# A change to a kernel

A Trainium2 kernel in Tile. Each change is traced through the code before it is run; then its result is given, and at the end why.

## The inputs

From the reference program:

~~~python
D_MODEL = 1024
BATCH = 1
SEQ = 1024
DEPTH = 1
A_HEADS = 8
A_HEAD_DIM = 64
A_QK = A_HEADS * 2 * A_HEAD_DIM
A_V = A_HEADS * 2 * A_HEAD_DIM
Q_BLOCK = 128
M_HEADS = 4
M_INNER = D_MODEL
M_HEAD_DIM = M_INNER // M_HEADS
CONV_WIDTH = 4
CHUNK = 64
NUM_BUCKETS = 32
MAX_DISTANCE = 128
D_FF = 4 * D_MODEL
N_IN = 2 * A_QK + A_V + 4 * M_INNER + 2 * M_HEADS + 2 * D_MODEL
EPS = 1e-6
kernel_name = "hybrid_diffattn_mlstm_gated_block"
_drawn_inputs = setup_inputs
def setup_inputs(seed: int = 0) -> dict:
    key = jax.random.key(seed)
    ks = jax.random.split(key, 24)
    nrm = lambda k, shape, sc: jax.random.normal(k, shape, jnp.float32) * sc
    gain = lambda k, shape: 1.0 + 0.02 * jax.random.normal(k, shape, jnp.float32)
    return {
        "x": nrm(ks[0], (BATCH, SEQ, D_MODEL), 1.0),
        "c": nrm(ks[1], (BATCH, D_MODEL), 1.0),
        "w_ada": nrm(ks[2], (DEPTH, D_MODEL, 6 * D_MODEL), 0.5 * D_MODEL ** -0.5),
        "b_ada": nrm(ks[3], (DEPTH, 6 * D_MODEL), 0.02),
        "norm_mix_g": gain(ks[4], (DEPTH, D_MODEL)),
        "norm_ffn_g": gain(ks[5], (DEPTH, D_MODEL)),
        "w_in": nrm(ks[6], (DEPTH, D_MODEL, N_IN), D_MODEL ** -0.5),
        "b_igate": nrm(ks[7], (DEPTH, M_HEADS), 0.1),
        "b_fgate": jnp.linspace(3.0, 6.0, M_HEADS, dtype=jnp.float32)[None, :] + nrm(ks[8], (DEPTH, M_HEADS), 0.1),
        "qn_g": gain(ks[9], (DEPTH, A_HEAD_DIM)),
        "kn_g": gain(ks[10], (DEPTH, A_HEAD_DIM)),
        "lam_qk": nrm(ks[11], (DEPTH, 4, A_HEAD_DIM), 0.1),
        "subln_g": gain(ks[12], (DEPTH, 2 * A_HEAD_DIM)),
        "rel_table": nrm(ks[13], (NUM_BUCKETS, A_HEADS), 0.5),
        "conv_w": nrm(ks[14], (DEPTH, CONV_WIDTH, 2 * M_INNER), CONV_WIDTH ** -0.5),
        "conv_b": nrm(ks[15], (DEPTH, 2 * M_INNER), 0.02),
        "mhn_g": gain(ks[16], (DEPTH, M_HEAD_DIM)),
        "w_a": nrm(ks[17], (DEPTH, A_V, D_MODEL), A_V ** -0.5),
        "w_m": nrm(ks[18], (DEPTH, M_INNER, D_MODEL), M_INNER ** -0.5),
        "w_out": nrm(ks[19], (DEPTH, D_MODEL, D_MODEL), D_MODEL ** -0.5),
        "w_ff1": nrm(ks[20], (DEPTH, D_MODEL, D_FF), D_MODEL ** -0.5),
        "w_ff2": nrm(ks[21], (DEPTH, D_FF, D_MODEL), D_FF ** -0.5),
    }
def setup_inputs(seed=0):
    import zlib
    import numpy as np
    out = dict(_drawn_inputs(seed))
    spreads = {}
    factors = {'norm_mix_g': 8.0,
     'norm_ffn_g': 6.206,
     'b_igate': 64.0,
     'qn_g': 8.0,
     'kn_g': 8.0,
     'lam_qk': 6.873,
     'subln_g': 32.024,
     'rel_table': 2.852,
     'conv_b': 64.0,
     'mhn_g': 34.288}
    for name, (base, spread) in spreads.items():
        noise = np.random.default_rng([zlib.crc32(name.encode()), seed]).standard_normal(out[name].shape)
        drawn = base * np.exp(spread * noise) if base else spread * noise
        out[name] = __import__('jax').numpy.asarray(drawn.astype(out[name].dtype))
    for name, factor in factors.items():
        out[name] = (out[name] * factor).astype(out[name].dtype)
    return out
~~~

## The kernel

This version passes the check below. Parts that the changes do not touch are left out, as marked.

~~~python
import math
from contextlib import ExitStack
import concourse.bass as bass
import concourse.tile as tile
from concourse import mybir
from concourse._compat import with_exitstack
F32 = mybir.dt.float32
F32R = mybir.dt.float32r
BF16 = mybir.dt.bfloat16
AF = mybir.ActivationFunctionType
ALU = mybir.AluOpType
AX = mybir.AxisListType
PSUM = bass.MemoryType.PSUM
DRAM = bass.MemoryType.DRAM
P = 128
S = 1024
D = 1024
NT = S // P
KT = D // P
AH = 8
MH = 4
DFF = 4096
# ... lines 23 to 37 left out
):
    nc = tc.nc
    x2 = x[0]
    out2 = out[0]
    cp = ctx.enter_context(tc.tile_pool(name="cp", bufs=1))
    dp = ctx.enter_context(tc.tile_pool(name="dp", bufs=1, space=DRAM))
    wp = ctx.enter_context(tc.tile_pool(name="wp", bufs=2))
    xp = ctx.enter_context(tc.tile_pool(name="xp", bufs=4))
    sp = ctx.enter_context(tc.tile_pool(name="sp", bufs=1))
    pp = ctx.enter_context(tc.tile_pool(name="pp", bufs=1, space=PSUM))
    BUFS = {"v": 4, "r": 8, "e": 4, "u": 2, "b": 2, "f": 5, "m": 4}
    def wt(tag, shape, name, dt=F32):
        return sp.tile(shape, dt, name=name, tag=tag, bufs=BUFS[tag])
    def bank(tag, name):
        return pp.tile([P, 512], F32, name=name, tag=tag, bufs={"mm": 2, "pa": 3, "pb": 3}[tag])
# ... lines 53 to 57 left out
    xn_d = dp.tile([S, D], F32, name="xn_d")
# ... lines 59 to 67 left out
    class Params:
        def __init__(self, name, n):
            self.n, self.r = n, 0
            self.rows = wt("u", [n, P], name + "r")
            self.cols = cp.tile([P, n], F32, name=name)
        def add(self, src, n):
            r = self.r
            pin(nc.sync.dma_start(self.rows[r:r + n, 0:src.shape[-1]], src))
            self.r += n
            return self.cols[:, r:r + n]
        def turn(self):
            tp = bank("pb", "tp")
# ... lines 80 to 90 left out
    shf = cp.tile([P, 2, KT], F32, name="shf")
    gsf = cp.tile([P, KT], F32, name="gsf")
# ... lines 93 to 97 left out
    at = cp.tile([P, 3, 2, MH], F32, name="at")
    dec = cp.tile([P, 2, MH], F32, name="dec")
    turn = [0]
    def split_lo(dst, src, hi, pool=None):
        if pool is None:
            turn[0] += 1
            pool = turn[0] % 2
        return (nc.gpsimd if pool else nc.vector).tensor_tensor(dst, src, hi.bitcast(F32), op=ALU.subtract)
    def load_w(parts, n, pool=None, factor=None):
        hi = wp.tile([P, 2048], F32R, name="w_hi", tag="wh")
        lo = wp.tile([P, 2048], F32R, name="w_lo", tag="wl")
        for q, (src, sel) in enumerate(parts):
            st = wp.tile([P, 1024], F32, name="w_st", tag="ws", bufs=2)
            m = src.shape[1]
            nc.sync.dma_start(st.rearrange("p (n c) -> p n c", n=m), src)
            sv = st.rearrange("p (n c) -> p n c", n=m)
            if factor is not None:
                nc.vector.tensor_tensor(sv, sv, factor(q), op=ALU.mult)
            hv, lv = (sel(t.rearrange("p (n c) -> p n c", n=n)) for t in (hi, lo))
            nc.scalar.activation(hv, sv, AF.Copy)
            split_lo(lv, sv, hv, pool)
        return tuple(t.rearrange("p (n c) -> p n c", n=n) for t in (hi, lo))
    def rows_of(n):
        return [(lambda v, q=q: v[:, q * n // 2:(q + 1) * n // 2, :]) for q in range(2)]
    def load_cols(w, c0, pool=None, factor=None):
        src = w[:, c0:c0 + 256].rearrange("(k p) c -> p k c", p=P)
        return load_w([(f(src), f) for f in rows_of(KT)], KT, pool, factor)
    def mm3(o, ah, al, bh, bl, first, last):
        nc.tensor.matmul(o, lhsT=ah, rhs=bh, start=first, stop=False)
        nc.tensor.matmul(o, lhsT=ah, rhs=bl, start=False, stop=False)
        nc.tensor.matmul(o, lhsT=al, rhs=bh, start=False, stop=last)
    class ActX:
        def __init__(self, name):
            self.t = [[xp.tile([P, 4, S], F32R, name=f"{name}{r}{i}", tag="x") for i in range(2)] for r in range(2)]
        def at(self, k, t0, n):
            return tuple(self.t[r][k // 4][:, k % 4, t0:t0 + n] for r in range(2))
    class ActY:
        def __init__(self, name):
            self.h = [wt("r", [P, S], f"{name}h{k}", F32R) for k in range(8)]
            self.l = [wt("v" if k < 4 else "e", [P, S], f"{name}l{k}", F32R) for k in range(8)]
        def at(self, k, t0, n):
            return self.h[k][:, t0:t0 + n], self.l[k][:, t0:t0 + n]
# ... lines 140 to 151 left out
    def proj_tok(a, w, o, j):
        for k in range(KT):
            ah, al = a.at(k, j * P, P)
            mm3(o, ah, al, w[0][:, k, :], w[1][:, k, :], k == 0, k == KT - 1)
    def proj_feat(a, w, o, c0, t0, n=512):
        for k in range(KT):
            bh, bl = a.at(k, t0, n)
            mm3(o, w[0][:, k, c0:c0 + P], w[1][:, k, c0:c0 + P], bh, bl, k == 0, k == KT - 1)
    def feat_steps(a, get_w, c0, t0, tag, out):
        box = []
        def step(q):
            if not q:
                box.append(bank(tag, "ps"))
            w = get_w()
            for k in range(q * KT // 2, (q + 1) * KT // 2):
                bh, bl = a.at(k, t0, 512)
                mm3(box[0], w[0][:, k, c0:c0 + P], w[1][:, k, c0:c0 + P], bh, bl, k == 0, k == KT - 1)
            if q == 2 - 1:
                out(box[0])
        return [lambda q=q: step(q) for q in range(2)]
    def tok_steps(a, get_w, j, tag, out):
        box = []
        def step(t, q):
            if not box:
                box.append(bank(tag, "ps"))
            w = get_w()
            for k in range(q * KT // 1, (q + 1) * KT // 1):
                ah, al = a.at(k, (j + t) * P, P)
                mm3(box[0][:, t * 256:(t + 1) * 256], ah, al, w[0][:, k, :], w[1][:, k, :], k == 0, k == KT - 1)
            if t and q == 1 - 1:
                out(box[0])
        return [lambda t=t, q=q: step(t, q) for t in range(2) for q in range(1)]
    def once(load):
        box = []
        def get():
            if not box:
                box.append(load())
            return box[0]
        return get
    def rsqrt(dst, src, n, scale):
        nc.vector.tensor_scalar(dst, src, scale, EPS, op0=ALU.mult, op1=ALU.add)
        nc.gpsimd.tensor_tensor(dst, dst, nhalf[:, 0:n], op=ALU.pow)
    def rsqrt_newton(dst, src, n, scale):
        nt = cp.tile([P, 2, 16], F32, name="nt", tag="nt", bufs=2)
        aa, tt = nt[:, 0, 0:n], nt[:, 1, 0:n]
        nc.vector.tensor_scalar(aa, src, scale, EPS, op0=ALU.mult, op1=ALU.add)
        nc.scalar.activation(dst, aa, AF.Ln)
        nc.scalar.activation(dst, dst, AF.Exp, scale=-0.5)
        nc.vector.tensor_tensor(tt, dst, dst, op=ALU.mult)
        nc.vector.scalar_tensor_tensor(tt, tt, -0.5, aa, op0=ALU.mult, op1=ALU.mult)
        nc.vector.scalar_tensor_tensor(dst, tt, 1.5, dst, op0=ALU.add, op1=ALU.mult)
    def run(steps):
        for f in steps:
            f()
    def weave(main, filler):
        done = 0
        for i, f in enumerate(main):
            f()
            want = (i + 1) * len(filler) // len(main)
            run(filler[done:want])
            done = want
# ... lines 213 to 222 left out
    xs, tps = {}, {}
    def x_square(j):
        xt = xs[j] = wt("v", [P, D], "xt")
        nc.sync.dma_start(xt, x2[j * P:(j + 1) * P, :])
        jk = wt("f", [P, D], "jk", BF16)
        pin(nc.scalar.activation(jk, xt, AF.Square, accum_out=ssx[:, j:j + 1]))
# ... lines 229 to 232 left out
    def x_turn(j):
        xt = xs.pop(j)
# ... lines 235 to 239 left out
        for q, tp in enumerate(tps.pop(j)):
# ... lines 241 to 243 left out
    def load_mod(q, j):
        wa = wt("e", [P, 2, 512], "wa")
        src = w_ada[0, j * P:(j + 1) * P, 0:2048].rearrange("p (s c) -> p s c", s=2)
# ... lines 247 to 261 left out
    def modulate(q):
# ... lines 263 to 275 left out
        def step(n):
            m, k = n // 2, n % 2 * 2
            v = xT[q][m][:, k:k + 2, :]
            for i in range(2):
                kk = q * 4 + k + i
                vi, g, b = v[:, i, :], gsc[:, kk:kk + 1], shg[:, 0, kk:kk + 1]
                if q:
                    pin(nc.vector.tensor_scalar(vi, vi, g, b, op0=ALU.mult, op1=ALU.add))
                else:
                    pin(nc.scalar.activation(vi, vi, AF.Identity, bias=b, scale=g))
            hh, hl = (hT.t[r][q][:, k:k + 2, m * 256:(m + 1) * 256] for r in range(2))
            pin(nc.scalar.activation(hh, v, AF.Copy))
            run(rest[-1:])
            rest.append(lambda: pin(split_lo(hl, v, hh, n % 2 > 0)))
            if n == 7:
                run(rest[-1:])
        return [lambda n=n: step(n) for n in range(8)]
    gb = cp.tile([P, 8], F32, name="gb")
    def first_unit(mos, wgs):
# ... lines 295 to 297 left out
        def half(q, js=range(NT)):
            ks = range(q * 4, q * 4 + 4)
            for j in js:
# ... lines 301 to 310 left out
                if j % 4 == 3:
                    for k in ks:
                        b = hT.at(k, (j // 4) * 512, 512)
                        nc.tensor.matmul(
                            gps[j // 4][0:16, :], lhsT=wgs[:, k, :], rhs=b[0], start=k == 0, stop=False,
                            skip_group_check=True,
                        )
                        nc.tensor.matmul(
                            gps[j // 4][0:8, :], lhsT=wgs[:, k, 0:8], rhs=b[1], start=False, stop=k == KT - 1,
                            skip_group_check=True,
# ... lines 321 to 327 left out
    def ml_gates(gps):
# ... lines 329 to 332 left out
        tp = bank("pa", "tp")
# ... lines 334 to 351 left out
        for q in range(2):
            tp = bank("pb", "tp")
# ... lines 354 to 369 left out
        tp = bank("pb", "tp")
# ... lines 371 to 382 left out
        cs, tot, end = ll[:, 0], ll[:, 1], ll[:, 2]
        nc.vector.tensor_tensor(cold, cold, cs, op=ALU.subtract)
# ... lines 385 to 397 left out
    def ada_unit(u):
        c0 = 2048 + u * 256
        box = []
        def gather():
            ac = cp.tile([P, 256], F32, name="ac", tag="ac", bufs=1)
            box.append(ac)
            src = w_ada[0][:, c0:c0 + 256].rearrange("(k p) c -> p k c", p=P)
            for q in range(2):
                st = wp.tile([P, 1024], F32, name="w_st", tag="ws", bufs=2)
# ... lines 407 to 416 left out
        def total():
            ac = box[0]
# ... lines 419 to 426 left out
            else:
# ... lines 428 to 431 left out
                s0 = (u - 4) * 2
# ... lines 433 to 437 left out
    def gate_unit(i):
        dst = (sga_d, sgm_d)[i // 4]
# ... lines 440 to 446 left out
            feat_steps(hT, get_w, t * P, t0, "mm", lambda ps, t=t, t0=t0: out(ps, t, t0))
            for t in range(2) for t0 in (0, 512)
        ), [])
    def ml_v(h, vts):
        w = []
        def step(jj):
            if not w:
                w.append(next_w())
            ps = bank("mm", "vps")
            for t in range(2):
                proj_tok(hT, w[0], ps[:, t * 256:(t + 1) * 256], jj * 2 + t)
            vt = wt("v", [P, 2, 2, 258], "vt", F32R)
            psv = ps.rearrange("p (t d) -> p t d", t=2)
            nc.scalar.activation(vt[:, :, 0, 0:256], psv, AF.Copy)
            nc.vector.tensor_tensor(vt[:, :, 1, 0:256], psv, vt[:, :, 0, 0:256].bitcast(F32), op=ALU.subtract)
            nc.gpsimd.memset(vt[:, :, 0, 256:258].bitcast(F32), 1.0)
            nc.gpsimd.memset(vt[:, :, 1, 256:258].bitcast(F32), 0.0)
            vts.append(vt)
# ... lines 465 to 467 left out
        return sum((tok_steps(hT, get_w, 2 * jj, "mm", lambda ps: mos.append(out_gate(ps))) for jj in range(4)), [])
    def ml_qk(h, qk, kcs):
        w = {}
        def step(i, t):
            scl = (0.5, 0.5 / 16.0)[i]
            if i not in w:
                w[i] = next_w()
            ch = i * 8 + h * 2 + t
            u = wt("u", [P, S + 3], "u")
            nc.gpsimd.memset(u[:, 0:3], 0.0)
            for t0 in (0, 512):
                ps = bank("mm", "ups")
                proj_feat(hT, w[i], ps, t * P, t0)
                nc.scalar.copy(u[:, 3 + t0:3 + t0 + 512], ps)
            ac = wt("b", [P, S], "cv")
            nc.vector.tensor_scalar(
                ac, u[:, 0:S], cvw[:, 0, ch:ch + 1], cvb[:, ch:ch + 1], op0=ALU.mult, op1=ALU.add
            )
            for j in range(1, 4):
                nc.vector.scalar_tensor_tensor(
                    ac, u[:, j:j + S], cvw[:, j, ch:ch + 1], ac, op0=ALU.mult, op1=ALU.add
                )
            sg = wt("e", [P, S], "sl")
            nc.scalar.activation(sg, ac, AF.Tanh, scale=0.5)
            nc.vector.scalar_tensor_tensor(ac, sg, 1.0, ac, op0=ALU.add, op1=ALU.mult)
            qh = wt("r", [P, S], "qk_h", F32R)
            ql = wt("r", [P, S], "qk_l", F32R)
            nc.scalar.activation(qh, ac, AF.Copy, scale=scl)
            nc.vector.scalar_tensor_tensor(ql, ac, scl, qh.bitcast(F32), op0=ALU.mult, op1=ALU.subtract)
            qk.append((qh, ql))
            if i == 1:
                kcs.append(ac)
        return [lambda i=i, t=t: step(i, t) for i in range(2) for t in range(2)]
    def ml_core(h, qk, kcs, vts, mos):
        state = {}
        def weights(g):
# ... lines 504 to 519 left out
            st = bank("pa", "st")
# ... lines 521 to 543 left out
        def keys(g):
            tp = bank("pb", "tp")
# ... lines 546 to 579 left out
        def inter(g):
            ch = state.pop(("ch", g))
            it = state["it", g] = wt("f", [P, 2, 258], "it")
            for tt in range(2):
                ts_ = slice(g * 256 + tt * P, g * 256 + (tt + 1) * P)
# ... lines 585 to 609 left out
        def finish(g):
# ... lines 611 to 615 left out
            tp = bank("pa", "tp")
# ... lines 617 to 627 left out
        def step(f, g):
            return lambda: f(g)
# ... lines 630 to 639 left out
        return steps, [step(finish, 3)]
    def at_start():
        tc.keep_in_program_order(nc.scalar.preload_act_table_set("natural_log_exp_and_others"))
        nc.vector.scalar_tensor_tensor(gsf, shf[:, 1, :], 1.0, gffn, op0=ALU.add, op1=ALU.mult)
# ... lines 644 to 647 left out
        lsum = cp.tile([P, 2], F32, name="lsum")
        nc.vector.tensor_reduce(lsum, lv[:, :, 0, :], axis=AX.X, op=ALU.add)
        nc.scalar.activation(lsum, lsum, AF.Exp)
        nc.vector.tensor_tensor(nlam, lsum[:, 1:2], lsum[:, 0:1], op=ALU.subtract)
        nc.vector.tensor_scalar(nlam, nlam, -LAM_INIT, None, op0=ALU.add)
        nc.vector.tensor_scalar(subg, subg, 1.0 - LAM_INIT, None, op0=ALU.mult)
        relt = cp.tile([32, AH], F32, name="relt")
        nc.sync.dma_start(relt, rel_table)
        hot = wt("b", [32, S], "hot")
        nc.sync.dma_start(hot, k_hot)
        ub = wt("b", [AH, S], "ub")
        for q in range(2):
            bp = bank("pb", "bp")
            nc.tensor.matmul(bp[0:AH, :], lhsT=relt, rhs=hot[:, q * 512:(q + 1) * 512], start=True, stop=True)
            nc.scalar.mul(ub[:, q * 512:(q + 1) * 512], bp[0:AH, :], 8.0)
# ... lines 663 to 665 left out
        nc.sync.dma_start(ub_d[:, P - 1:S + P - 1], ub)
    def at_qk(h, hd):
        get_w = once(next_w)
        hd["raw"] = {}
        def out(ps, hf, jj):
            if jj == 0:
                hd["raw"][hf] = wt("u", [P, 4, 256], "raw")
            nc.scalar.copy(hd["raw"][hf][:, jj * 2:jj * 2 + 2, :], ps.rearrange("p (t c) -> p t c", t=2))
        return sum((
            tok_steps(hT, get_w, hf * 4 + jj * 2, "mm", lambda ps, hf=hf, jj=jj: out(ps, hf, jj))
            for hf in range(2) for jj in range(2)
        ), [])
    def at_v(h, vts):
        w = []
        def step(jj):
            if not w:
                w.append(next_w())
            ps = bank("mm", "vps")
            for t in range(2):
                proj_tok(hT, w[0], ps[:, t * 256:(t + 1) * 256], jj * 2 + t)
            vt = wt("v", [P, 4, 2, P], "va", F32R)
            psv = ps.rearrange("p (a d) -> p a d", a=4)
            nc.scalar.activation(vt[:, :, 0, :], psv, AF.Copy)
            nc.vector.tensor_tensor(vt[:, :, 1, :], psv, vt[:, :, 0, :].bitcast(F32), op=ALU.subtract)
            vts.append(vt)
        return [lambda jj=jj: step(jj) for jj in range(4)]
    def at_prep(h, hd):
        hd["q"] = {}
        def norm(hf):
            if hf == 0:
                hd["k"] = [wt("r", [P, S], "kb", F32R) for _ in range(2)]
                bs = hd["bs"] = wt("b", [P, S], "bs")
                nc.sync.dma_start(
                    bs, bass.AP(tensor=ub_d.tensor, offset=ub_d.offset + h * (S + P), ap=[[1, P], [1, S]])
                )
            raw = hd["raw"][hf]
            sq = wt("e", [P, 4, 256], "sq")
            nc.scalar.activation(sq, raw, AF.Square)
            rr = cp.tile([P, 16], F32, name="rr", tag="rr", bufs=2)
            nc.vector.tensor_reduce(rr, sq.rearrange("p t (g d) -> p (t g) d", d=64), axis=AX.X, op=ALU.add)
            rsqrt_newton(rr, rr, 16, 1.0 / 64)
            rv = raw.rearrange("p t (g d) -> p (t g) d", d=64)
            nc.vector.tensor_tensor(rv, rv, rr.unsqueeze(2).to_broadcast([P, 16, 64]), op=ALU.mult)
        def turn_(hf, i):
            if i == 0:
                hd["q"][hf] = [wt("r", [P, 2, 512], "qe", F32R) for _ in range(2)]
            qe, kb = hd["q"][hf], hd["k"]
            ts_ = slice(hf * 512, hf * 512 + 512)
            tp = bank("pb", "tp")
            for t in range(4):
                nc.tensor.transpose(tp[:, t * P:(t + 1) * P], hd["raw"][hf][:, t, i * P:(i + 1) * P], ident)
            for e in range(2):
                pr = slice(e * 64, e * 64 + 64)
                po = slice(64 - e * 64, 128 - e * 64)
                if i == 0:
                    hi, lo = qe[e][pr, 0, :], qe[e][pr, 1, :]
                else:
                    hi, lo = kb[e][pr, ts_], kb[e][po, ts_]
                nc.scalar.activation(hi, tp[pr, :], AF.Copy, scale=qg[pr, i:i + 1])
                nc.vector.scalar_tensor_tensor(
                    lo, tp[pr, :], qg[pr, i:i + 1], hi.bitcast(F32), op0=ALU.mult, op1=ALU.subtract
# ... lines 727 to 733 left out
    def at_core(h, hd, vts):
        state = {}
        def soft(qi):
            hf, q4 = qi // 4, qi % 4
            n = (qi + 1) * P
            mneg = cp.tile([P, 4], F32, name="mneg", tag="mneg", bufs=3)
            ssum = cp.tile([P, 4], F32, name="ssum", tag="ssum", bufs=3)
            es = []
            for e in range(2):
                ee = wt("e", [P, S], "ee")
                step = 512 if n % 512 in (0, 256, 384) or n < 512 else n // 2
                for c0 in range(0, n, step):
                    w = min(step, n - c0)
                    lg = bank("pa", "lg")
                    for r in range(2):
                        nc.tensor.matmul(
                            lg[:, 0:max(256, w)], lhsT=hd["q"][hf][e][:, r, q4 * P:(q4 + 1) * P],
                            rhs=hd["k"][e][:, c0:c0 + max(256, w)], start=r == 0, stop=r == 1,
                        )
                    first = 3.0e38 if c0 == 0 else mneg[:, 2 + e:3 + e]
                    last = mneg[:, e:e + 1] if c0 + w >= n else mneg[:, 2 + e:3 + e]
                    nc.vector.tensor_tensor_reduce(
                        ee[:, c0:c0 + w], lg[:, 0:w], hd["bs"][:, n - c0 - w:n - c0][:, ::-1], -0.125, first,
                        ALU.add, ALU.min, last,
                    )
                nc.scalar.activation(
                    ee[:, 0:n], ee[:, 0:n], AF.Exp, bias=mneg[:, e:e + 1], scale=-1.0, accum_out=ssum[:, e:e + 1]
                )
                es.append(ee)
# ... lines 763 to 770 left out
        def turn_p(qi):
            pe = state[qi][0]
            state["pt", qi] = []
            for g in range((qi + 4) // 4):
                nb = min(4, qi + 1 - g * 4)
                tp = bank("pb", "tp")
                for b in range(nb):
                    kk = g * 4 + b
                    nc.tensor.transpose(tp[:, b * P:(b + 1) * P], pe[:, kk * P:(kk + 1) * P], ident)
                pth = wt("f", [P, 512], "pth", F32R)
                ptl = wt("f", [P, 512], "ptl", F32R)
                nc.scalar.activation(pth[:, 0:nb * P], tp[:, 0:nb * P], AF.Copy)
                nc.vector.tensor_tensor(
                    ptl[:, 0:nb * P], tp[:, 0:nb * P], pth[:, 0:nb * P].bitcast(F32), op=ALU.subtract
                )
                state["pt", qi].append((pth, ptl))
        def sums(qi):
            hf, q4 = qi // 4, qi % 4
            if q4 == 0:
                state["y", hf] = (wt("m", [P, 4, P], "yt"), cp.tile([P, 4], F32, name="ssy", tag="ssy", bufs=2))
            yt, ssy = state["y", hf]
            _, ssum = state.pop(qi)
            pts = state.pop(("pt", qi))
            pv = bank("pb", "pv")
# ... lines 795 to 801 left out
            nc.scalar.activation(yt[:, q4, :], pv[:, 128:256], AF.Copy, scale=ssum[:, 2:3])
# ... lines 803 to 805 left out
            nc.scalar.activation(pv[:, 256:384], yt[:, q4, :], AF.Square, accum_out=ssy[:, q4:q4 + 1])
            if q4 == 3:
                (rsqrt_newton if h < AH - 1 else rsqrt)(ssy, ssy, 4, 1.0 / P)
                nc.vector.tensor_tensor(yt, yt, ssy.unsqueeze(2).to_broadcast([P, 4, P]), op=ALU.mult)
        def finish(hf):
            yt, _ = state.pop(("y", hf))
            tp = bank("pb", "tp")
            for t in range(4):
                nc.tensor.transpose(tp[:, t * P:(t + 1) * P], yt[:, t, :], ident)
            yo = wt("m", [P, 512], "ya")
            nc.scalar.activation(yo, tp, AF.Copy, scale=subg)
            nc.gpsimd.dma_start(ya_d[h * P:(h + 1) * P, hf * 512:(hf + 1) * 512], yo)
        steps = []
        for n in range(8 + 1):
            if n < 8:
                steps.append(lambda qi=n: soft(qi))
            if 0 <= n - 1 < 8:
                steps.append(lambda qi=n - 1: turn_p(qi))
            if n >= 1:
                steps.append(lambda qi=n - 1: sums(qi))
            if n == 5:
                steps.append(lambda: finish(0))
        return steps, [lambda: finish(1)]
    def reload(a, src, pool=None):
        def step(t0, k):
            st = wp.tile([P, 2, 512], F32, name="w_st", tag="ws", bufs=2)
            nc.sync.dma_start(st, src[k * P:(k + 2) * P, t0:t0 + 512].rearrange("(k p) t -> p k t", p=P))
            for i in range(2):
                ah, al = a.at(k + i, t0, 512)
                nc.scalar.activation(ah, st[:, i, :], AF.Copy)
                split_lo(al, st[:, i, :], ah, pool)
        return [lambda t0=t0, k=k: step(t0, k) for t0 in (0, 512) for k in range(0, KT, 2)]
    def gated(src, f0, t0):
        sg = wt("f", [P, 512], "sg")
        nc.sync.dma_start(sg, src[f0:f0 + P, t0:t0 + 512])
# ... lines 841 to 845 left out
    def m_unit(ym, u):
        get_w = once(next_w)
        def part(t, t0):
            f0 = u * 256 + t * P
            box = []
            steps = feat_steps(
                ym, get_w, t * P, t0, "mm",
                lambda ps: nc.gpsimd.dma_start(mb_d[f0:f0 + P, t0:t0 + 512], box[0](ps)),
            )
            def start():
                box.append(gated(sgm_d, f0, t0))
                steps[0]()
            return [start] + steps[1:]
        return sum((part(t, t0) for t0 in (0, 512) for t in range(2)), [])
    def cols(c0, pool=None):
        plan.append(lambda: load_cols(w_in[0], c0, pool))
    def gate_cols(i):
        cols((C_GA, C_GM)[i // 4] + (i % 4) * 256, True)
    def qk_cols(h):
        srcs = [
            w_in[0][:, c0 + h * P:c0 + (h + 1) * P].rearrange("(k p) c -> p k c", p=P) for c0 in (C_AQ, C_AK)
        ]
        plan.append(lambda: load_w([(srcs[q], lambda v, q=q: v[:, :, q * P:(q + 1) * P]) for q in range(2)], KT, True))
    AT_GATES = {0: 3, 2: 4, 4: 5, 5: 6, 6: 7}
    cols(C_MO)
    for h in range(MH):
        for c0 in (C_MQ, C_MK, C_MV):
            cols(c0 + h * 256)
# ... lines 874 to 885 left out
    for u in range(4):
        plan.append(lambda u=u: load_cols(w_m[0], u * 256, True))
    ada = [ada_unit(u) for u in range(16)]
    qk, kcs, vts, mos = [], [], [], []
    for j in range(NT + 3):
        if j < NT:
            x_square(j)
        if 1 <= j <= NT:
            x_turn(j - 1)
        if j < NT:
            x_rms(j)
        if 2 <= j < NT + 2:
# ... lines 898 to 900 left out
        if j == 2:
            par = Params("par", 67)
            gmix = par.add(row(norm_mix_g), KT)
            bada = par.add(row(b_ada), 6 * KT).rearrange("p (s k) -> p s k", s=6)
            gffn = par.add(row(norm_ffn_g), KT)
# ... lines 906 to 909 left out
            wg = wt("f", [P, KT, 8], "wg")
            wgs = wt("f", [P, KT, 16], "wgs", F32R)
            pin(nc.sync.dma_start(wg, w_in[0][:, C_MG:C_MG + 8].rearrange("(k p) c -> p k c", p=P)))
            nc.scalar.activation(wgs[:, :, 0:8], wg, AF.Copy)
            nc.vector.tensor_tensor(wgs[:, :, 8:16], wg, wgs[:, :, 0:8].bitcast(F32), op=ALU.subtract)
            for i, g in enumerate((b_igate, b_fgate)):
# ... lines 916 to 919 left out
    weave(modulate(0), [lambda j=j: load_mod(1, j) for j in range(NT)])
    half, gps = first_unit(mos, wgs)
    half(0, range(5))
    later = modulate(1)
    half(0, range(5, NT))
    run(later)
    ahead()
    half(1)
# ... lines 928 to 932 left out
    qg = cp.tile([P, 2], F32, name="qg")
    for i, g in enumerate((qn_g, kn_g)):
        for hf in range(2):
            nc.sync.dma_start(qg[hf * 64:(hf + 1) * 64, i:i + 1], g.rearrange("o d -> d o"))
    late = []
    heads = [dict() for _ in range(AH)]
    for h in range(MH):
        a = ada[4 * h:4 * h + 4]
        qs, vs = ml_qk(h, qk, kcs), ml_v(h, vts)
        run(qs[0:3] + late + [a[0][0]] + qs[3:4] + vs + [a[0][1]])
# ... lines 943 to 949 left out
            o = at_qk(0, heads[0])
            n = len(o) // 2
            filler = [a[1][0]] + o[:n] + [a[1][1], a[2][0]] + o[n:] + [a[2][1], a[3][0], at_start]
        weave(core, filler)
        late = late + [a[3][1]]
    vts = []
    run(at_v(0, vts) + late + at_prep(0, heads[0]))
    late = []
    for h in range(AH):
        core, nlate = at_core(h, heads[h], vts)
        filler = list(late)
        if h + 1 < AH:
            filler += at_qk(h + 1, heads[h + 1])
            if h in AT_GATES:
                filler += gate_unit(AT_GATES[h])
            filler += at_prep(h + 1, heads[h + 1])
        else:
            ym = ActX("ym")
            units = sum((m_unit(ym, u) for u in range(4)), [])
            filler += reload(ym, ym_d, True) + units[0:12 * 2]
        weave(core, filler)
        late = nlate
        if h % 2 and h + 1 < AH:
            vts = []
            run(at_v(h + 1, vts))
    ya = ActY("ya")
    weave(late + units[12 * 2:], reload(ya, ya_d, False))
    mg = ActX("mg")
    for u in range(4):
        w = load_cols(w_a[0], u * 256, True)
        for t in range(2):
            f0 = u * 256 + t * P
            for t0 in (0, 512):
                mb = wt("m", [P, 512], "mb")
                nc.sync.dma_start(mb, mb_d[f0:f0 + P, t0:t0 + 512])
                gate = gated(sga_d, f0, t0)
                ps = bank("mm", "mps")
                proj_feat(ya, w, ps, t * P, t0)
                sg = gate(ps)
                nc.vector.tensor_tensor(sg, sg, mb, op=ALU.add)
# ... lines 990 to 1094 stand in the diff
]
_OUTS = [((1, S, D), "float32")]
def _constants():
    import numpy as np
    u = np.arange(P)
    sq = np.stack([
        np.eye(P), u[:, None] <= u[None, :], np.ones((P, P)),
    ]).astype(np.float32)
    dist = np.arange(S)
    nf = np.maximum(dist, 1).astype(np.float32)
    large = 16 + (np.log(nf / np.float32(16)) / np.float32(math.log(128 / 16)) * np.float32(16)).astype(np.int32)
    bucket = np.where(dist < 16, dist, np.minimum(large, 31))
    hot = (bucket[None, :] == np.arange(32)[:, None]).astype(np.float32)
    i = np.arange(32)[:, None] // 4
    t = np.arange(S)[None, :]
    rows = np.stack([t >= i * P, t != (i + 1) * P]).astype(np.float32)
    return {"k_sq": sq, "k_hot": hot, "k_rows": rows}
def kernel(**inputs):
    import numpy as _np
    import concourse.bacc as _bacc
    import concourse.tile as _tile
    from concourse import mybir as _mybir
    from concourse.bass_utils import run_bass_kernel_spmd as _run
    nc = _bacc.Bacc("TRN2", target_bir_lowering=False, num_devices=1)
    arrays, args = {}, []
    given = {n: _np.ascontiguousarray(inputs[n]) for n in _INS}
    for name, a in {**given, **_constants()}.items():
        arrays[f"in_{name}_dram"] = a
        args.append(nc.dram_tensor(f"in_{name}_dram", a.shape, _mybir.dt.from_np(a.dtype), kind="ExternalInput").ap())
    for i, (shape, dtype) in enumerate(_OUTS):
        dt = _mybir.dt.from_np(_np.dtype(dtype))
        args.append(nc.dram_tensor(f"out_{i}_dram", shape, dt, kind="ExternalOutput").ap())
    with _tile.TileContext(nc) as tc:
        kernel_body(tc, *args)
    r = _run(nc, [arrays], core_ids=[0])
    got = tuple(r.results[0][f"out_{i}_dram"] for i in range(len(_OUTS)))
    return got[0]
~~~

## The check

Each version is built for the chip and then run in the instruction-level simulator with its race detector on. The run must end, and the outputs must be finite and agree with the reference within bounds. A version can fail by a data race, a semaphore race, a deadlock, NaN or inf, wrong values, a read of memory that it has not written, or a refusal by the build. The simulator fills memory that was never written with NaN and refuses most reads of bytes that still belong to an earlier tile. Tile gives a tile its slot at its first write; tiles of one tag take their slots in the order in which the code first writes them, while other ready work may be reordered; a deadlock over slots is found when the kernel is built. The race detector takes semaphore waits and drains, with what follows from them, as order. Queue order serves between TensorE's matmuls and transposes, except in the row-tile case below; on another engine it does not order a compute instruction's write after an earlier compute instruction's read, whatever the distance. It also counts as data races, when nothing orders them, two engines on one PSUM bank and 32-partition quadrant, reads included; two matmuls from different row tiles of one tiling mode into one bank and quadrant; and two Pool instructions in which different Q7 cores both read or both write the same 16 partitions, the cores being counted from each operand's start partition. A wait on an engine's compute instruction covers its earlier compute instructions. Most reads of SBUF or PSUM bytes last written under another tensor's name are refused, padding included.

## Change 1, to the kernel above

~~~diff
--- before.py
+++ after.py
@@ -990,105 +990,361 @@
                 gh, gl = mg.at(u * 2 + t, t0, 512)
                 nc.scalar.activation(gh, sg, AF.Copy, scale=0.5)
                 nc.vector.scalar_tensor_tensor(gl, sg, 0.5, gh.bitcast(F32), op0=ALU.mult, op1=ALU.subtract)
-    hF = ActY("hF")
     gta = [wt("f", [P, 512], "gta") for _ in range(2)]
     for i in range(2):
         nc.sync.dma_start(gta[i], gt_d[0, :, i * 512:(i + 1) * 512])
-    def out_proj(hf, u):
+    ssq = cp.tile([P, NT, 4], F32, name="ssq")
+    ssf = cp.tile([P, NT], F32, name="ssf")
+    def x_rows(hf):
+        tags = ("v",) * 4 if hf else ("u", "u", "b", "b")
+        xr = [wt(tags[t], [P, D], "xr") for t in range(4)]
+        for t in range(4):
+            j = hf * 4 + t
+            nc.sync.dma_start(xr[t], x2[j * P:(j + 1) * P, :])
+        return xr
+    def out_w(u):
         g2 = gta[u // 2][:, (u % 2) * 256:(u % 2) * 256 + 256].unsqueeze(1).to_broadcast([P, 4, 256])
-        w = load_cols(w_out[0], u * 256, True, lambda q: g2)
+        return load_cols(w_out[0], u * 256, True, lambda q: g2)
+    def out_proj(hf, xr, w, u, n):
         cs = slice(u * 256, (u + 1) * 256)
-        for jj in range(2):
-            rows = slice((hf * 4 + jj * 2) * P, (hf * 4 + jj * 2 + 2) * P)
-            xs = wt("m", [P, 2, 256], "xs")
-            nc.sync.dma_start(xs, x2[rows, cs].rearrange("(t p) d -> p t d", p=P))
+        def step(jj):
             ps = bank("mm", "wps")
             for t in range(2):
                 proj_tok(mg, w, ps[:, t * 256:(t + 1) * 256], hf * 4 + jj * 2 + t)
-            nc.vector.tensor_tensor(xs, ps.rearrange("p (t c) -> p t c", t=2), xs, op=ALU.add)
-            nc.gpsimd.dma_start(xn_d[rows, cs].rearrange("(t p) d -> p t d", p=P), xs)
-    def norm2(hf):
-        xr = []
-        def rows(t):
-            j = hf * 4 + t
-            xt = wt("u" if t < 2 else "b", [P, D], "xf")
-            nc.sync.dma_start(xt, xn_d[j * P:(j + 1) * P, :])
-            jk = wt("f", [P, D], "jk", BF16)
-            ssf = cp.tile([P, 1], F32, name="ssf", tag="ssf", bufs=4)
-            nc.scalar.activation(jk, xt, AF.Square, accum_out=ssf)
-            rsqrt(ssf, ssf, 1, 1.0 / D)
-            nc.vector.tensor_scalar(xt, xt, ssf, None, op0=ALU.mult)
-            xr.append(xt)
+            for t in range(2):
+                xt = xr[jj * 2 + t]
+                j = hf * 4 + jj * 2 + t
+                nc.vector.tensor_tensor(xt[:, cs], ps[:, t * 256:(t + 1) * 256], xt[:, cs], op=ALU.add)
+                jk = wt("f", [P, 256], "jk", BF16)
+                nc.scalar.activation(jk, xt[:, cs], AF.Square, accum_out=ssq[:, j, u:u + 1])
+            if n == 3:
+                js = slice(hf * 4 + jj * 2, hf * 4 + jj * 2 + 2)
+                for t in range(2):
+                    nc.sync.dma_start(
+                        xn_d[(js.start + t) * P:(js.start + t + 1) * P, :], xr[jj * 2 + t]
+                    )
+                nc.vector.tensor_reduce(ssf[:, js], ssq[:, js, :], axis=AX.X, op=ALU.add)
+                rsqrt(ssf[:, js], ssf[:, js], 2, 1.0 / D)
+                for t in range(2):
+                    xt, r = xr[jj * 2 + t], ssf[:, js.start + t:js.start + t + 1]
+                    nc.vector.tensor_scalar(xt, xt, r, None, op0=ALU.mult)
+        return [lambda jj=jj: step(jj) for jj in range(2)]
+    def norm_feat(hf, xr, dst):
         def feat(k):
             tp = bank("pb", "tp")
             for t in range(4):
                 nc.tensor.transpose(tp[:, t * P:(t + 1) * P], xr[t][:, k * P:(k + 1) * P], ident)
-            hv = wt("f", [P, 512], "hv")
-            nc.vector.tensor_scalar(hv, tp, gsf[:, k:k + 1], shf[:, 0, k:k + 1], op0=ALU.mult, op1=ALU.add)
-            fh, fl = hF.at(k, hf * 512, 512)
-            nc.scalar.activation(fh, hv, AF.Copy)
-            split_lo(fl, hv, fh)
-        return [lambda t=t: rows(t) for t in range(4)], [lambda k=k: feat(k) for k in range(KT)]
-    for u in range(4):
-        out_proj(0, u)
-    rows0, feat0 = norm2(0)
-    run(rows0)
-    for u in range(2):
-        out_proj(1, u)
-    run(feat0[0:4])
-    out_proj(1, 2)
-    run(feat0[4:8])
-    out_proj(1, 3)
-    rows1, feat1 = norm2(1)
-    run(rows1)
+            nc.vector.tensor_scalar(dst(k), tp, gsf[:, k:k + 1], shf[:, 0, k:k + 1], op0=ALU.mult, op1=ALU.add)
+        return [lambda k=k: feat(k) for k in range(KT)]
+    def parts(dst, src, pool):
+        nc.scalar.activation(dst[0], src, AF.Copy)
+        split_lo(dst[1], src, dst[0], pool)
+    def sub(o, a, b, pool):
+        (nc.gpsimd if pool else nc.vector).tensor_tensor(o, a, b, op=ALU.subtract)
+    def add(o, a, b, pool):
+        (nc.gpsimd if pool else nc.vector).tensor_tensor(o, a, b, op=ALU.add)
     NG = DFF // 256
-    gtf = wt("b", [P, D], "gtf")
+    act_d = dp.tile([DFF, S], F32, name="act_d")
+    xr0 = x_rows(0)
+    ws = {}
+    for n in range(4):
+        ws[n] = out_w(n)
+        run(out_proj(0, xr0, ws[n], n, n))
+    eb = [wt("e", [P, 2, 512], f"eb{k}") for k in range(4)]
+    rb = [[wt("r", [P, 2, 512], f"rb{r}{k}", F32R) for r in range(2)] for k in range(4)]
+    e_at = lambda k: eb[k // 2][:, k % 2, :]
+    r_at = lambda k: (rb[k // 2][0][:, k % 2, :], rb[k // 2][1][:, k % 2, :])
+    feat0 = norm_feat(0, xr0, e_at)
+    def half0(k):
+        feat0[k]()
+        parts(r_at(k), e_at(k), k % 2)
+    xr1 = x_rows(1)
+    f0 = [lambda k=k: half0(k) for k in range(KT)]
+    o = []
+    for n in range(4):
+        u = 3 - n
+        def load(u=u):
+            if u < 2:
+                ws[u] = out_w(u)
+        o.append(load)
+        o += [lambda n=n, u=u, i=i: out_proj(1, xr1, ws[u], u, n)[i]() for i in range(2)]
+    run(o[0:4])
+    for i in range(8):
+        f0[i]()
+        if i % 2:
+            run(o[4 + i:6 + i])
+    wturn = [0]
+    def w_tile():
+        wturn[0] += 1
+        t = wp.tile([P, 2048], F32R, name="w_op", tag="wh" if wturn[0] % 2 else "wl")
+        return t.rearrange("p (s r k c) -> p s r k c", s=2, r=2, k=4)
+    def mm_block(ps, a, b, first):
+        for k in range(4):
+            (ah, al), (bh, bl) = a(k), b(k)
+            for r, (p, q) in enumerate(((ah, bh), (ah, bl), (al, bh))):
+                nc.tensor.matmul(
+                    ps, lhsT=p, rhs=q, start=first and k == 0 and r == 0, stop=k == 3 and r == 2,
+                    skip_group_check=True,
+                )
+    def lhs(t, s):
+        return lambda k: (t[:, s, 0, k, :], t[:, s, 1, k, :])
+    B = {}
+    B[1] = r_at
+    B[2] = lambda k: r_at(4 + k)
+    class Group:
+        def __init__(self, g):
+            self.g = g
+        def store(self, t, t0, c):
+            r0 = self.g * 256 + t * P
+            nc.sync.dma_start(act_d[r0:r0 + P, t0:t0 + 512], c)
+        def square(self, dst, c):
+            nc.vector.scalar_tensor_tensor(dst, c, 0.0, c, op0=ALU.max, op1=ALU.mult)
+        def prod(self, i, ps, first):
+            mm_block(ps, self.a[i], B[i], first)
+        def load(self, early=False):
+            g = self.g
+            self.a = {}
+            if early:
+                st = wp.tile([P, 1024], F32, name="w_st", tag="ws", bufs=2)
+                st = st.rearrange("p (k c) -> p k c", k=KT)
+                nc.sync.dma_start(st, w_ff1[0][:, g * 256:g * 256 + P].rearrange("(k p) c -> p k c", p=P))
+                t = w_tile()
+                for s in range(2):
+                    parts((t[:, s, 0], t[:, s, 1]), st[:, s * 4:s * 4 + 4, :], True)
+                    self.a[1 + s] = lhs(t, s)
+                return
+            self.st = []
+            for q in range(2):
+                if g % 2:
+                    st = wt("u", [P, 1024], "w_st")
+                else:
+                    st = wp.tile([P, 1024], F32, name="w_st", tag="ws", bufs=2)
+                st = st.rearrange("p (k c) -> p k c", k=4)
+                nc.sync.dma_start(
+                    st, w_ff1[0][q * 512:(q + 1) * 512, g * 256:(g + 1) * 256].rearrange("(k p) c -> p k c", p=P)
+                )
+                self.st.append(st)
+        def weights(self, order):
+            (a11, a21), (a12, a22) = ((st[:, :, 0:P], st[:, :, P:2 * P]) for st in self.st)
+            out = []
+            for n, i in enumerate(order):
+                if n % 2 == 0:
+                    t = w_tile()
+                s = n % 2
+                if i == 7:
+                    s3 = wt("f", [P, 4, P], "s3")
+                    sub(s3, a11, a21, True)
+                    src = s3
+                elif i == 5:
+                    add(a21, a21, a22, True)
+                    src = a21
+                elif i == 6:
+                    sub(a11, a21, a11, True)
+                    src = a11
+                elif i == 3:
+                    sub(a12, a12, a11, True)
+                    src = a12
+                else:
+                    src = {1: a11, 2: a12, 4: a22}[i]
+                parts((t[:, s, 0], t[:, s, 1]), src, LOPS[i])
+                self.a[i] = lhs(t, s)
+        def first(self):
+            pa = bank("mm", "pa1")
+            self.m1 = wt("m", [P, 512], "m1")
+            self.prod(1, pa, True)
+            nc.scalar.activation(self.m1, pa, AF.Copy)
+            self.pa = pa
+        def second(self):
+            self.prod(2, self.pa, False)
+            c = wt("f", [P, 512], "c11")
+            nc.scalar.activation(c, self.pa, AF.Relu)
+            nc.vector.tensor_tensor(c, self.pa, c, op=ALU.mult)
+            self.store(0, 0, c)
+        def p7(self):
+            self.pc = bank("pb", "pc")
+            self.m7 = wt("m", [P, 512], "m7")
+            self.prod(7, self.pc, True)
+            nc.scalar.activation(self.m7, self.pc, AF.Copy)
+        def p5(self):
+            self.pb = bank("pa", "pb5")
+            self.prod(5, self.pb, True)
+            add(self.m7, self.pb, self.m7, False)
+        def p6(self):
+            pd = bank("mm", "pd")
+            self.prod(6, pd, True)
+            add(self.m1, pd, self.m1, False)
+            add(self.m7, self.m7, self.m1, False)
+            self.square(self.m7, self.m7)
+            self.store(1, 512, self.m7)
+        def p3(self):
+            self.prod(3, self.pb, False)
+            c = wt("f", [P, 512], "c12")
+            add(c, self.pb, self.m1, False)
+            self.square(c, c)
+            self.store(0, 512, c)
+        def p4(self):
+            self.prod(4, self.pc, False)
+            add(self.m1, self.pc, self.m1, False)
+            self.square(self.m1, self.m1)
+            self.store(1, 0, self.m1)
+    LOPS = {1: True, 2: True, 3: True, 4: True, 5: True, 6: True, 7: True}
+    PRE = 4
+    groups = [Group(g) for g in range(NG)]
+    for g in groups[0:2]:
+        g.load(True)
+    raw = xp.tile([P, 2, 4, 512], F32, name="raw", tag="x")
+    b_at = lambda k: raw[:, k // 4, k % 4, :]
+    feat1 = norm_feat(1, xr1, b_at)
+    for g in groups[0:2]:
+        g.first()
+    for g in groups[2:PRE]:
+        g.load(True)
+    for g in groups[0:2]:
+        g.second()
+    run(feat1[0:2])
+    for g in groups[2:PRE]:
+        g.first()
+    run(feat1[2:5])
+    for g in groups[2:PRE]:
+        g.second()
+    run(feat1[5:8])
+    T = {}
+    for i in (7, 5, 6, 4):
+        t = xp.tile([P, 2, 4, 512], F32R, name=f"t{i}", tag="x")
+        T[i] = t
+        B[i] = lambda k, t=t: (t[:, 0, k, :], t[:, 1, k, :])
+        if i == 6:
+            vb = [wt("v", [P, 2, 512], "vb", F32R) for _ in range(4)]
+            B[3] = lambda k: (vb[k][:, 0, :], vb[k][:, 1, :])
+        for k in range(4):
+            b11, b21, b12, b22 = e_at(k), e_at(4 + k), b_at(k), b_at(4 + k)
+            if i == 7:
+                src = wt("f", [P, 512], "t3")
+                sub(src, b22, b12, False)
+            elif i == 5:
+                src = b12
+                sub(b12, b12, b11, False)
+            elif i == 6:
+                parts(B[3](k), b22, True)
+                src = b22
+                sub(b22, b22, b12, False)
+            else:
+                src = b21
+                sub(b21, b21, b22, False)
+            parts(B[i](k), src, k % 2)
+    for n, g in enumerate(groups):
+        g_early = n < PRE
+        a_keep = g.a if g_early else None
+        g.load()
+        if g_early:
+            g.a = a_keep
+            g.weights((7, 5, 6, 3, 4))
+            for f in (g.p7, g.p5, g.p6, g.p3, g.p4):
+                f()
+        else:
+            g.weights((1, 7, 2, 5, 6, 3, 4))
+            for f in (g.first, g.p7, g.second, g.p5, g.p6, g.p3, g.p4):
+                f()
+    NC = DFF // 1024
+    order = (1, 7, 2, 4, 5, 6, 3)
+    acc = []
+    for n in range(3):
+        acc.append(xp.tile([P, 2, 4, 512], F32, name=f"acc{n}", tag="x"))
+    au, aa, av, ab, ac = (acc[n // 2][:, n % 2] for n in range(5))
+    for q, t0, c0 in ((aa, 0, 0), (ab, 0, 512), (ac, 512, 0), (av, 512, 512)):
+        nc.sync.dma_start(q, xn_d[t0:t0 + 512, c0:c0 + 512].rearrange("(t p) c -> p t c", p=P))
+    xs2 = xp.tile([P, 4, 2, 512], F32R, name="s_op", tag="x")
+    sets = {}
+    ub = [wt(t, [P, 2, 512], "s_op", F32R) for t in ("u", "u", "b", "b")]
+    sets["s", 0] = lambda k: (ub[k][:, 0, :], ub[k][:, 1, :])
+    sets["s", 1] = lambda k: (xs2[:, k, 0, :], xs2[:, k, 1, :])
+    for n in range(2):
+        tt = [wp.tile([P, 2048], F32R, name="t_op", tag=t).rearrange("p (k r c) -> p k r c", k=2, r=2) for t in ("wh", "wl")]
+        sets["t", n] = lambda k, tt=tt: (tt[k // 2][:, k % 2, 0, :], tt[k // 2][:, k % 2, 1, :])
+    cnt = [0]
+    def pool():
+        cnt[0] += 1
+        return cnt[0] % 2 > 0
+    st = {}
+    def fetch(c):
+        for half in range(2):
+            for k in range(4):
+                r0 = c * 1024 + half * 512 + k * P
+                w = wt("v" if half else "e", [P, D], "w2")
+                nc.sync.dma_start(w, w_ff2[0][r0:r0 + P, :])
+                (nc.gpsimd if pool() else nc.vector).tensor_tensor(w, w, gtf, op=ALU.mult)
+                a = wt("r", [P, S], "act")
+                nc.sync.dma_start(a, act_d[r0:r0 + P, :])
+                st[c, half, k] = (a, w)
+    def prep(c, n):
+        i = order[n % 7]
+        s, t = sets["s", n % 2], sets["t", n % 2]
+        for k in range(4):
+            (a1, w1), (a2, w2) = st[c, 0, k], st[c, 1, k]
+            a11, a21, a12, a22 = a1[:, 0:512], a1[:, 512:1024], a2[:, 0:512], a2[:, 512:1024]
+            b11, b12, b21, b22 = w1[:, 0:512], w1[:, 512:1024], w2[:, 0:512], w2[:, 512:1024]
+            if i == 1:
+                l, r = a11, b11
+            elif i == 7:
+                l, r = wt("m", [P, 512], "s3"), wt("f", [P, 512], "t3")
+                sub(l, a11, a21, pool())
+                sub(r, b22, b12, pool())
+            elif i == 2:
+                l, r = a12, b21
+            elif i == 4:
+                l, r = a22, b21
+                sub(b12, b12, b11, pool())
+                sub(b11, b22, b12, pool())
+                sub(b21, b21, b11, pool())
+            elif i == 5:
+                l, r = a21, b12
+                add(a21, a21, a22, pool())
+            elif i == 6:
+                l, r = a11, b11
+                sub(a11, a21, a11, pool())
+            else:
+                l, r = a12, b22
+                sub(a12, a12, a11, pool())
+            parts(s(k), l, pool())
+            parts(t(k), r, pool())
+    banks = {}
+    def product(c, n):
+        i = order[n % 7]
+        s, t = sets["s", n % 2], sets["t", n % 2]
+        if i in (1, 5):
+            banks["p"] = [bank(b, "p2") for b in ("mm", "mm", "pa", "pa")]
+        elif i in (7, 6):
+            banks["q"] = [bank(b, "q2") for b in ("pb", "pb", "pb", "pa")]
+        bs = banks["p" if i in (1, 2, 5, 3) else "q"]
+        d = {1: au, 7: av, 2: aa, 4: ac, 5: av, 6: au, 3: ab}[i]
+        last = c == NC - 1
+        for j in range(4):
+            ps = bs[j]
+            mm_block(ps, lambda k, j=j: tuple(v[:, j * P:(j + 1) * P] for v in s(k)), t, i in (1, 5, 7, 6))
+            if i == 1 and c == 0:
+                nc.scalar.activation(au[:, j], ps, AF.Copy)
+            elif i != 6 or not last:
+                add(d[:, j], ps, d[:, j], False)
+            if last and i in (4, 5):
+                for q in {4: (ac,), 5: (av, ab)}[i]:
+                    add(q[:, j], q[:, j], au[:, j], True)
+            if last and i == 6:
+                for q in (ac, av, ab):
+                    add(q[:, j], ps, q[:, j], False)
+            if last:
+                for q, t0, c0 in {2: ((aa, 0, 0),), 6: ((ac, 4, 0), (av, 4, 512)), 3: ((ab, 0, 512),)}.get(i, ()):
+                    nc.sync.dma_start(out2[(t0 + j) * P:(t0 + j + 1) * P, c0:c0 + 512], q[:, j])
+    gtf = wp.tile([P, 1024], F32, name="gtf", tag="ws", bufs=2)
     nc.sync.dma_start(gtf, gt_d[1])
-    acc = []
-    for j in range(NT):
-        if j % 4 == 0:
-            acc4 = xp.tile([P, 4, D], F32, name=f"acc{j}", tag="x")
-        acc.append(acc4[:, j % 4, :])
-        nc.sync.dma_start(acc[j], xn_d[j * P:(j + 1) * P, :])
-    def ff1(g):
-        w = load_cols(w_ff1[0], g * 256, True)
-        a4 = xp.tile([P, 4, S], F32R, name="act", tag="x")
-        a = [[a4[:, 2 * t + i, :] for i in range(2)] for t in range(2)]
-        def step(t, t0):
-            ts_ = slice(t0, t0 + 512)
-            ps = bank("mm", "fps")
-            proj_feat(hF, w, ps, t * P, t0)
-            sq = wt("f", [P, 512], "sqr")
-            nc.scalar.activation(sq, ps, AF.Relu)
-            nc.vector.tensor_tensor(sq, ps, sq, op=ALU.mult)
-            ah, al = a[t][0][:, ts_], a[t][1][:, ts_]
-            nc.scalar.activation(ah, sq, AF.Copy)
-            split_lo(al, sq, ah, True)
-        return a, [lambda t=t, t0=t0: step(t, t0) for t0 in (0, 512) for t in range(2)]
-    def ff2(g, a):
-        src = w_ff2[0][g * 256:(g + 1) * 256, :].rearrange("(k p) c -> p k c", p=P)
-        w = load_w([(f(src), f) for f in rows_of(2)], 2, True, lambda q: gtf.unsqueeze(1))
-        for j in range(NT):
-            js = slice(j * P, (j + 1) * P)
-            for c0 in (0, 512):
-                cs = slice(c0, c0 + 512)
-                ps = bank("pa" if c0 else "pb", "o2")
-                for k in range(2):
-                    mm3(ps, a[k][0][:, js], a[k][1][:, js], w[0][:, k, cs], w[1][:, k, cs], k == 0, k == 1)
-                nc.vector.tensor_tensor(acc[j][:, cs], ps, acc[j][:, cs], op=ALU.add)
-                if g == NG - 1:
-                    nc.sync.dma_start(out2[js, cs], acc[j][:, cs])
-    a0, s0 = ff1(0)
-    a1, s1 = ff1(1)
-    weave(s0[0:2] + s1[0:2], feat1)
-    run(s0[2:4] + s1[2:4])
-    pend = [a0, a1]
-    for g in range(2, NG + 2):
-        ff2(g - 2, pend.pop(0))
-        if g < NG:
-            a, st = ff1(g)
-            run(st)
-            pend.append(a)
+    fetch(0)
+    prep(0, 0)
+    for n in range(7 * NC):
+        c = n // 7
+        if n + 1 < 7 * NC:
+            prep((n + 1) // 7, n + 1)
+        if n % 7 == 5 and c + 1 < NC:
+            fetch(c + 1)
+        product(c, n)
 _INS = [
     "x", "c", "w_ada", "b_ada", "norm_mix_g", "norm_ffn_g", "w_in", "b_igate", "b_fgate", "qn_g", "kn_g",
     "lam_qk", "subln_g", "rel_table", "conv_w", "conv_b", "mhn_g", "w_a", "w_m", "w_out", "w_ff1", "w_ff2",
~~~

### Trace

1. Hunk, part by part.
 - `hF` (tags "r", "v", "e") goes; `ssq` [P,8,4] and `ssf` [P,8] arrive in `cp`.
 - `x_rows`, `out_w`, `out_proj`: residual rows stay in SBUF ("u","u","b","b" for half 0, "v" for half 1), with partial square sums per 256 columns.
 - `norm_feat`, `parts`, `sub`, `add`, then `act_d` in DRAM.
 - `eb` (4 of "e"), `rb` (8 of "r"), and the list `o` interleaved with `f0`.
 - `Group`: ff1 as seven-product Winograd blocks. Banks "mm", "pa", "pb"; `m1` and `m7` on tag "m"; `PRE = 4`.
 - `raw`, `t7`, `t5`, `t6`, `t4` on tag "x"; `vb` on "v".
 - ff2: `acc0..2` and `xs2` on "x", `fetch`, `prep`, `product`, and the output stores.

2. Out projection, half 0: for n = 0..3, `ws[n] = out_w(n)` takes one "wh" and one "wl" slot, two of each existing. `ws[2]` and `ws[3]` stay live for half 1. `load` reloads only for `u < 2`, so half 1 uses 3, 2, then the reloaded 1, 0. After u = 3 and u = 2 are consumed, their slots free. This closes on `if u < 2: ws[u] = out_w(u)`.

3. Is every element of `o` run? Each n appends one `load` and two steps, so `o` has 12 entries: n=0 at 0,1,2; n=1 at 3,4,5; n=2 at 6,7,8; n=3 at 9,10,11. `run(o[0:4])` runs 0..3. In the loop, `run(o[4 + i:6 + i])` for odd i gives 5:7, 7:9, 9:11, 11:13. Entry 4 never runs. It is n=1, u=2, jj=0: rows of j = 4 and 5, columns 512:768.

4. What follows from step 3: `accum_out=ssq[:, j, u:u + 1]` is never issued for j = 4, 5 with u = 2. At n = 3, `tensor_reduce(ssf[:, js], ssq[:, js, :], ...)` with js = 4:6 reads all four columns. Two columns of `ssq`, a fresh single-use `cp` tile, are then read unwritten. Such a run would meet never-written bytes (filled with NaN), and two row blocks would lack a quarter of the projection. This is a run-time fault; whether the build gets that far is still to be settled.

5. Winograd algebra of ff1. `weights` forms S3 = a11 − a21 (7), S1 = a21 + a22 (5), S2 = S1 − a11 (6), S4 = a12 − S2 (3). The T side forms T3 = b22 − b12, T1 = b12 − b11, T2 = b22 − T1, and b21 − T2, with the original b22 copied to `B[3]` before its change. C22 = P7 + P5 + P1 + P6, C12 = P5 + P3 + U2, C21 = P7 + P4 + U2, C11 = P1 + P2. The stores `(0,0)`, `(0,512)`, `(1,0)`, `(1,512)` agree. The algebra closes.

6. PSUM reuse: `prod(2, self.pa, False)` continues after an engine read `pa`. The Trainium skill's PSUM page says a synchronised read in the middle of a group is allowed, and a matmul without `first_mm` adds where the bit is set. The bits were set by product 1 over the same 512 columns, and the tile keeps its bank. This holds for `pb` (5, 3) and `pc` (7, 4) as well.

7. Bank slots: `pa1` for groups 0, 1 fills "mm" (2); `second` frees both before `groups[2:PRE]` reach `first`. "pb" serves `feat1` and later `pc`. No ring is seen here.

8. Tag "x" has 4 slots. `mg` held four, last read by the out projection. Then `raw`, `t7`, `t5`, `t6` take all four, and `t4` is a fifth. Must `raw` outlive `t4`'s first write? For i = 4 the reads of `raw` are `sub(b21, b21, b22, False)`, whose destination lies in `eb`; none of the four needs `t4`. The subs of k = 1..3 can therefore complete before the `parts` of k = 0 get a slot. That closes, since other ready work may go ahead.

9. Tag "m" has 4 slots: `BUFS = {..., "m": 4}`. Who takes them? `first` does `self.m1 = wt("m", [P, 512], "m1")`, written by `nc.scalar.activation(self.m1, pa, AF.Copy)`. `groups[0:2]` call it, then `groups[2:PRE]` with `PRE = 4`. That gives m1 of groups 0, 1, 2, 3: four tiles, four slots. `second` writes `c11` on tag "f" and does not touch `m1`.

10. Can any of these be released before the next "m" write? The next is `self.m7 = wt("m", [P, 512], "m7")` in group 0's `p7`, first written by `nc.scalar.activation(self.m7, self.pc, AF.Copy)`. Group 0's `m1` is still accessed in `p6` (`add(self.m1, pd, self.m1, False)` and `add(self.m7, self.m7, self.m1, False)`), in `p3`, and in `p4` with its store. Groups 1 to 3 keep theirs until their own later `p4`.

11. Could reordering free group 0's `m1` anyway? One of its accessors is `add(self.m7, self.m7, self.m1, False)`, which reads `m7` after `add(self.m7, self.pb, self.m7, False)`, which reads the copy that first writes `m7`. That copy needs a slot. So release of `m1`(0) needs `m7`(0), and `m7`(0) needs a slot.

12. The other three: `m1`(1) is released only after its own `m7`(1) exists, and "m" tiles are first written in code order, so `m7`(1) follows `m7`(0). The same goes for 2 and 3. Earlier "m" tiles (`mo`, `yt`, `ya`, `mb`) have their last accessors before this section and only free the slots that the four `m1` fill. No fifth slot exists, so the ring has no way out on any schedule.

13. Would a smaller early count have fitted? With three `m1` and one `m7` the tag is exactly full and group 0 finishes, freeing two. With four it is one short, so the count is not a matter of scheduling luck.

14. Remaining places. Space: new `cp` tiles are 128 and 32 bytes per partition, and other new SBUF tiles sit on existing tags within sizes already used (`u` 1027 words, `x` 4096 words). Engine legality: `add(..., True)` and `sub(..., True)` on GpSimd take SBUF operands only; PSUM sums pass `False`. In `product`, last-chunk Pool adds read `q` and `au`, both SBUF. `w_tile` splits 2·2·4·128 = 2048. ff2: "p2" takes mm, mm, pa, pa and "q2" takes pb, pb, pb, pa, eight in all, matching the banks. No refusal is found here.

15. Weighing: two faults stand. The skipped `o[4]` would show in the run as a read of `ssq` columns never written. The "m" ring is met sooner, because a slot deadlock is found when the kernel is built, and it is certain on every schedule. The forecast is a deadlock at group 0's first write of `m7`, with all four "m" slots held by the `m1` tiles of groups 0 to 3.

Verdict before the run: it deadlocks (chance of passing: 2 in 100).

### Result

The version deadlocked.

~~~text
DeadlockException: Deadlock detected!
Tile w_st_15608 (needed by I-15609, InstDMACopy from kernel.py::1123) is waiting for a slot of tag 'u' of pool 'sp' (bufs=2); all of that tag's slots are held by w_st_15410, w_st_15412.
Tile w2_17365 (needed by I-17366, InstDMACopy from kernel.py::1274) is waiting for a slot of tag 'v' of pool 'sp' (bufs=4); all of that tag's slots are held by vb_15274, vb_15275, vb_15276, vb_15277.
Tile m7_15334 (needed by I-15347, InstActivation from kernel.py::1167) is waiting for a slot of tag 'm' of pool 'sp' (bufs=4); all of that tag's slots are held by m1_15058, m1_15073, m1_15146, m1_15161.
Tile w_st_15707 (needed by I-15708, InstDMACopy from kernel.py::1123) is waiting for a slot of tag 'ws' of pool 'wp' (bufs=2); all of that tag's slots are held by w_st_15509, w_st_15511.
Tile acc0_17327 (needed by I-17330, InstDMACopy from kernel.py::1255) is waiting for a slot of tag 'x' of pool 'xp' (bufs=4); all of that tag's slots are held by t4_15298, t5_15260, t6_15273, t7_15243.
Tile w2_17809 (needed by I-17810, InstDMACopy from kernel.py::1274) is waiting for a slot of tag 'e' of pool 'sp' (bufs=4); all of that tag's slots are held by w2_17345, w2_17350, w2_17355, w2_17360.
If the tiles on a line above must be live at the same time, raise bufs= for their tag or give some of them another tag.
  line 1383, in kernel: with _tile.TileContext(nc) as tc:
~~~

## Trying a fix

Steps 9 to 12 found it: m7_15334 waits on tag "m" (bufs=4), held by m1_15058, m1_15073, m1_15146 and m1_15161, the four early groups. Step 13 gives the count that fits. Step 3's skipped o[4] is a second fault, mended here too.

~~~diff
--- before.py
+++ after.py
@@ -1073,5 +1073,5 @@
         f0[i]()
         if i % 2:
-            run(o[4 + i:6 + i])
+            run(o[3 + i:5 + i])
     wturn = [0]
     def w_tile():
@@ -1189,5 +1189,5 @@
             self.store(1, 0, self.m1)
     LOPS = {1: True, 2: True, 3: True, 4: True, 5: True, 6: True, 7: True}
-    PRE = 4
+    PRE = 3
     groups = [Group(g) for g in range(NG)]
     for g in groups[0:2]:
~~~

Three m1 tiles leave one "m" slot for group 0's m7, and that group's end frees two. Group 3 takes the ordinary path. The slices after o[0:4] become 4:6, 6:8, 8:10 and 10:12, so each step runs once and ssq is filled. Three early operand tiles shift the "wh"/"wl" turn, but each tag still needs at most two per group. No space is added; the rest of the new code, not yet run, carries the remaining risk. Chance of passing: 83 in 100.

The patched version passed the check.

The patched version passed the check; it was not run on a chip. `PRE = 3` cures the slot ring. It gives up group 3's early `first` and `second`, which lay around `feat1`. No run tested either hunk alone. The step that the slice hunk restores writes no tile of tag "m", so the end of the ring is due to `PRE = 3`; that the skipped entry would fail a run is read from the code.

## Why change 1 failed

The deciding rule has two halves: tiles of one tag are first written in code order, as the check states, and a slot comes free only after its tile's last access. Where every holder of a full tag can be released only after a later tile of that tag is written, that later tile waits for ever.

Before the change, out projection used tag "m" for `xs`, loaded, added to and stored within one step, and ff1 used no "m" tile, so in that stretch nothing on that tag outlived its step.

The other waits in the message are likely consequences: those tiles stand behind group products that cannot finish.

The second fault has its own rule: consecutive slices of a step list must meet end to end, since an entry left between them is never issued, and a later reader of its output meets bytes that are unwritten, as in `ssq`, or not updated, as in the rows of `xr1`.

On a chip. The build stops while the instructions are being ordered, so no program exists and nothing reaches a chip.

The trace in hindsight. Steps 9 to 12 decided it, and the message bears them out. Step 8's question, whether tag "x" closes a ring on `t4`, is settled too: the message lists `t4` among the holders, so it got its slot. The skipped entry of steps 3 and 4 was never met in a run, since the build stopped first; the patched version runs every entry of `o`.

To carry over. When a change keeps tiles of one tag alive from an early phase to a later one, count them against the tag's `bufs` and leave slots for the new tiles of that tag that must be written before any of them can be released.
